# A change to a kernel

A Trainium2 kernel in Tile. Each change is traced through the code before it is run; then its result is given, and at the end why.

## The inputs

From the reference program:

~~~python
D_MODEL = 1024
BATCH = 1
SEQ = 1024
DEPTH = 2
PLE_DIM = 256
HEAD_DIM = 64
DA_HEADS = 4
DA_V = 2 * HEAD_DIM
DA_QK = DA_HEADS * 2 * HEAD_DIM
DA_WIDTH = DA_HEADS * DA_V
MLA_HEADS = 8
MLA_NOPE = 64
MLA_ROPE = 32
MLA_V = 64
MLA_Q_RANK = 256
MLA_KV_RANK = 128
MLA_WIDTH = MLA_HEADS * MLA_V
SW_HEADS = 8
SW_KV_HEADS = 2
SW_GROUP = SW_HEADS // SW_KV_HEADS
SW_WINDOW = 128
SW_WIDTH = SW_HEADS * HEAD_DIM
N_BRANCHES = 3
REL_BUCKETS = 32
REL_MAX_DIST = 128
BIAS_HEADS = DA_HEADS + SW_HEADS
Q_BLOCK = 128
ROPE_THETA = 10000.0
EPS = 1e-6
NEG = -1e30
IN_SIZES = (DA_QK, DA_QK, DA_WIDTH, DA_WIDTH,
            MLA_Q_RANK, MLA_KV_RANK, MLA_ROPE, MLA_WIDTH,
            SW_HEADS * HEAD_DIM, SW_KV_HEADS * HEAD_DIM, SW_KV_HEADS * HEAD_DIM, SW_WIDTH,
            N_BRANCHES * D_MODEL)
IN_TOTAL = sum(IN_SIZES)
kernel_name = "hybrid_diffattn_mla_swa_gated_merge"
_drawn_inputs = setup_inputs
def setup_inputs(seed: int = 0) -> dict:
    key = jax.random.key(seed)
    ks = jax.random.split(key, 24)
    f32 = jnp.float32
    def nrm(k, shape, scale):
        return jax.random.normal(k, shape, f32) * scale
    def gain(k, shape):
        return 1.0 + 0.05 * jax.random.normal(k, shape, f32)
    start = jax.random.randint(ks[2], (BATCH, 1), 0, 4096, dtype=jnp.int32)
    positions = start + jnp.arange(SEQ, dtype=jnp.int32)[None, :]
    return {
        "x": nrm(ks[0], (BATCH, SEQ, D_MODEL), 1.0),
        "p": nrm(ks[1], (DEPTH, BATCH, SEQ, PLE_DIM), 1.0),
        "positions": positions,
        "rel_bias": nrm(ks[3], (REL_BUCKETS, BIAS_HEADS), 0.3),
        "norm_pre": gain(ks[4], (DEPTH, D_MODEL)),
        "norm_post": gain(ks[5], (DEPTH, D_MODEL)),
        "w_in": nrm(ks[6], (DEPTH, D_MODEL, IN_TOTAL), D_MODEL ** -0.5),
        "da_lambda": nrm(ks[7], (DEPTH, 4, HEAD_DIM), 0.1),
        "da_subln": gain(ks[8], (DEPTH, DA_V)),
        "mla_q_norm": gain(ks[9], (DEPTH, MLA_Q_RANK)),
        "mla_w_qb": nrm(ks[10], (DEPTH, MLA_Q_RANK, MLA_HEADS * (MLA_NOPE + MLA_ROPE)), MLA_Q_RANK ** -0.5),
        "mla_kv_norm": gain(ks[11], (DEPTH, MLA_KV_RANK)),
        "mla_w_kvb": nrm(ks[12], (DEPTH, MLA_KV_RANK, MLA_HEADS * (MLA_NOPE + MLA_V)), MLA_KV_RANK ** -0.5),
        "sw_sinks": nrm(ks[13], (DEPTH, SW_HEADS), 0.5),
        "w_br_a": nrm(ks[14], (DEPTH, DA_WIDTH, D_MODEL), DA_WIDTH ** -0.5),
        "w_br_b": nrm(ks[15], (DEPTH, MLA_WIDTH, D_MODEL), MLA_WIDTH ** -0.5),
        "w_br_c": nrm(ks[16], (DEPTH, SW_WIDTH, D_MODEL), SW_WIDTH ** -0.5),
        "w_out": nrm(ks[17], (DEPTH, D_MODEL, D_MODEL), D_MODEL ** -0.5),
        "w_ple_gate": nrm(ks[18], (DEPTH, D_MODEL, D_MODEL), D_MODEL ** -0.5),
        "w_ple_proj": nrm(ks[19], (DEPTH, PLE_DIM, D_MODEL), PLE_DIM ** -0.5),
    }
def setup_inputs(seed=0):
    import zlib
    import numpy as np
    out = dict(_drawn_inputs(seed))
    spreads = {}
    factors = {'mla_q_norm': 6.614, 'mla_kv_norm': 3.902, 'sw_sinks': 8.0}
    for name, (base, spread) in spreads.items():
        noise = np.random.default_rng([zlib.crc32(name.encode()), seed]).standard_normal(out[name].shape)
        drawn = base * np.exp(spread * noise) if base else spread * noise
        out[name] = __import__('jax').numpy.asarray(drawn.astype(out[name].dtype))
    for name, factor in factors.items():
        out[name] = (out[name] * factor).astype(out[name].dtype)
    return out
~~~

## The kernel

This version passes the check below. Parts that the changes do not touch are left out, as marked.

~~~python
import math
from contextlib import ExitStack
import numpy as np
import concourse.bacc as _bacc
import concourse.bass as bass
import concourse.tile as tile
from concourse import mybir
from concourse.bass_utils import run_bass_kernel_spmd
F32 = mybir.dt.float32
F32R = mybir.dt.float32r
I32 = mybir.dt.int32
AF = mybir.ActivationFunctionType
ALU = mybir.AluOpType
AX = mybir.AxisListType
P = 128
S = 1024
D = 1024
DEPTH = 2
KT = D // P
PLE = 256
NEG = -1e30
EPS = 1e-6
FILL = (3, 2, 2, 1, 1, 5, 3)
BANKS = dict(mm=3, av=1, sc=2, tr=2)
OFF = dict(aq=0, ak=512, av=1024, az=1536, bq=2048, bkv=2304, bkr=2432, bz=2464,
           cq=2976, ck=3488, cv=3616, cz=3744, g=4256)
ROPE_INV = (
# ... lines 28 to 31 left out
TWO_PI = (6.283203125, -1.7762184143066406e-05, -5.5631971918046474e-08, -4.298538521657624e-12)
POW20_MOD = (0.3369140625, -8.803496893960983e-05)
PI_BELOW = 3.1415925
MLA_SCALE = 96.0 ** -0.5
def t5_bucket(n):
    if n < 16:
        return n
    return min(16 + int(math.log(n / 16) / math.log(8.0) * 16), 31)
def consts_main():
    c = np.zeros((P, 260), np.float32)
    c[:, 0:128] = np.eye(P, dtype=np.float32)
    q, j = np.arange(P)[:, None], np.arange(P)[None, :]
    c[:, 128:256] = np.where(j > q, np.float32(NEG), np.float32(0.0))
    for p in range(P):
        c[p, 256] = np.float32(ROPE_INV[p % 16])
    return c
class Builder:
    def __init__(self, tc, ctx, io):
        self.tc, self.nc, self.ctx, self.io = tc, tc.nc, ctx, io
        self.n = 0
    def uid(self, s):
        self.n += 1
        return f"{s}_{self.n}"
    def pool(self, name, ctx=None, **kw):
        kw.setdefault("bufs", 1)
        return (ctx or self.ctx).enter_context(self.tc.tile_pool(name=self.uid(name), **kw))
    def copy(self, eng, out, in_, scale=None):
        nc = self.nc
        if eng == "a":
# ... lines 61 to 64 left out
        else:
# ... lines 66 to 68 left out
            else:
                e.tensor_scalar(out, in_, scale, None, ALU.mult)
    def split(self, H, L, src, he="a", le="v", scale=None):
        nc = self.nc
        self.copy(he, H, src, scale)
        h = H.bitcast(F32)
        if scale is None:
            (nc.vector if le == "v" else nc.gpsimd).tensor_tensor(L, src, h, ALU.subtract)
        else:
            nc.vector.scalar_tensor_tensor(L, src, scale, h, ALU.mult, ALU.subtract)
    def keep(self, ins):
        return self.tc.keep_in_program_order(ins)
    def mm(self, ps, terms):
        n = len(terms)
        for i, (w, x) in enumerate(terms):
            self.nc.tensor.matmul(ps, w, x, start=i == 0, stop=i == n - 1)
    def setup(self):
# ... lines 86 to 92 left out
        self.ones = cp.tile([P, P], F32, name="ones")
        nc.vector.memset(self.ones, 1.0)
        self.eps = cp.tile([P, 1], F32, name="eps")
        nc.vector.memset(self.eps, EPS)
        nc.scalar.activation(pe.tile([P, 1], F32, name="root"), self.eps, AF.Sqrt)
        self.x0 = [pe.tile([P, D], F32, tag="x", bufs=8, name=self.uid("x")) for _ in range(8)]
        self.pe = pe
        cm = cp.tile([P, 260], F32, name="cm")
        pre = [cp.tile([P, 8], F32, name=f"pre{l}") for l in range(DEPTH)]
        self.pi = cp.tile([P, P], I32, name="pi")
        self.tb = pe.tile([P, 32, 12], F32, name="tb")
        self.W0 = []
        def load_x(t):
            nc.sync.dma_start(self.x0[t], io["x"][0, t * P:(t + 1) * P, :])
# ... lines 107 to 124 left out
        self.ps = self.pool("psum", space=bass.MemoryType.PSUM)
        self.dr = self.pool("dram", space=bass.MemoryType.DRAM)
        self.xT_d = self.dr.tile([D, S], F32, name="xT_d")
        self.o_d = {(l, b): self.dr.tile([512, S], F32, name=f"o_d{l}{b}")
                    for l in range(DEPTH) for b in "abc"}
        self.g_d = self.dr.tile([3 * D, S], F32, name="g_d")
        self.z_d = {(l, b): self.dr.tile([512, S], F32, name=f"z_d{l}{b}")
                    for l in range(DEPTH) for b in "abc"}
        self.bias_d = self.dr.tile([P, 12 * 384], F32, name="bias_d")
        self.rope_d = self.dr.tile([3, 16, S], F32, name="rope_d")
        self.r_d = {(l, b): self.dr.tile([n, S], F32, name=f"r_d{l}{b}")
                    for l in range(DEPTH) for b, n in (("a", 4), ("b", 8), ("c", 8))}
        self.vecs = [{"pre": pre[l]} for l in range(DEPTH)]
    def setup_vecs(self):
        nc, io, cp = self.nc, self.io, self.cp
        for l in range(DEPTH):
# ... lines 141 to 144 left out
            for nm, src, k in (("subln", io["da_subln"][l], 1), ("qn", io["mla_q_norm"][l], 2),
                               ("kvn", io["mla_kv_norm"][l], 1), ("post", io["norm_post"][l], 8)):
                t = cp.tile([P, k], F32, name=f"{nm}{l}")
# ... lines 148 to 150 left out
    def setup_lambda(self, tp):
        nc, io = self.nc, self.io
        for l in range(DEPTH):
            lm = tp.tile([P, 4, 64], F32, tag="lm", name=f"lm{l}")
# ... lines 155 to 157 left out
            pr = tp.tile([P, 2, 64], F32, tag="pr", name=f"pr{l}")
            lv = lm.rearrange("p (a b) d -> p a b d", b=2)
            nc.gpsimd.tensor_tensor(pr, lv[:, :, 0, :], lv[:, :, 1, :], ALU.mult)
            sm = tp.tile([P, 2], F32, tag="sm", name=f"sm{l}")
# ... lines 162 to 164 left out
            nlam = self.cp.tile([P, 1], F32, name=f"nlam{l}")
# ... lines 166 to 168 left out
            sub = self.cp.tile([P, 1], F32, name=f"sub{l}")
            nc.gpsimd.tensor_scalar(sub, self.vecs[l]["subln"], 1.0 - lam_init, None, ALU.mult)
            self.vecs[l]["sub"] = sub
    def setup_bias(self, tp):
# ... lines 173 to 176 left out
        G = tp.tile([P, 12, 384], F32, name="G")
# ... lines 178 to 186 left out
    def setup_trig(self, tp):
        nc, pi = self.nc, self.pi
        ang, v, k, d1, d0, a1 = (tp.tile([P, P], F32, name=n) for n in
                                 ("ang", "vv", "kk", "d1", "d0", "a1"))
        V = nc.vector
        def rnd(out, in_, step):
            m = 1.5 * 2.0 ** 23 * step
            V.tensor_scalar(out, in_, m, None, ALU.add)
            V.tensor_scalar(out, out, m, None, ALU.subtract)
        def fold(x, dc):
            for d, c in dc:
                V.scalar_tensor_tensor(x, d, -TWO_PI[c], x, ALU.mult, ALU.add)
# ... lines 199 to 218 left out
        tr = tp.tile([P, 3, P], F32, name="trig")
        sn = tp.tile([P, 2, P], F32, name="sincos")
# ... lines 221 to 226 left out
        self.cosT = self.cp.tile([P, 8, 2, 16], F32, name="cosT")
        self.sinT = self.cp.tile([P, 8, 2, 16], F32, name="sinT")
# ... lines 229 to 240 left out
    def load_raw(self, src, pool=None, bufs=2, tag="w"):
        kt, n = src.shape[0] // P, src.shape[1]
        raw = (pool or self.w).tile([P, kt, n], F32, tag=tag + "r", bufs=bufs, name=self.uid("wr"))
        self.nc.sync.dma_start(raw, src.rearrange("(k p) n -> p k n", p=P))
        return raw
    def load_w(self, src, arr=None, le="v", pool=None, bufs=2, tag="w"):
        pool = pool or self.w
        kt, n = src.shape[0] // P, src.shape[1]
        raw = self.W0.pop(0) if self.W0 else self.load_raw(src, pool, bufs, tag)
        if arr is not None:
            return arr(raw)
        H = pool.tile([P, kt, n], F32R, tag=tag + "H", bufs=bufs, name=self.uid("wH"))
        L = pool.tile([P, kt, n], F32R, tag=tag + "L", bufs=bufs, name=self.uid("wL"))
        with self.tc.high_priority():
            self.split(H, L, raw, he="a", le=le)
        return H, L
    def psum(self, tag):
        return self.ps.tile([P, 512], F32, tag=tag, bufs=BANKS[tag],
                            name=self.uid(tag))
    def group(self, ps, kts, stat, mov):
        terms = []
        for kt in range(kts):
            sH, sL = stat(kt)
            mH, mL = mov(kt)
            terms += [(sH, mH), (sH, mL), (sL, mH)]
        n = len(terms)
        for i, (w, x) in enumerate(terms):
            self.nc.tensor.matmul(ps, w, x, start=i == 0, stop=i == n - 1)
            if i % 6 == 5:
                yield
    def unit(self, W, kts, rhs, evac, c0=0, halves=(0, 1), m=P, tag="mm"):
        H, L = W
        for hf in halves:
            ps = self.psum(tag)
            yield from self.group(ps[:m], kts, lambda kt: (H[:, kt, c0:c0 + m], L[:, kt, c0:c0 + m]),
                                  lambda kt: rhs[hf][kt])
            with self.tc.high_priority():
                evac(hf, ps)
            yield
    def big_tiles(self):
        return [[tuple(self.big.tile([P, 512], F32R, tag="big", bufs=32, name=self.uid("big"))
                       for _ in range(2)) for kt in range(KT)] for hf in range(2)]
    def win(self, l, c, n=P):
        return self.io["w_in"][l][:, c:c + n]
    def later(self, *gens, front=False):
        gens = list(gens)
        if front:
            i = 1 if self.fillers and self.fillers[0] is self.started else 0
            self.fillers[i:i] = gens
        else:
            self.fillers += gens
        return gens
    def fill(self, n):
        while n > 0 and self.fillers:
            self.started = self.fillers[0]
            try:
                next(self.fillers[0])
                n -= 1
            except StopIteration:
                self.fillers.pop(0)
    def drain(self, *gens):
        if self.fillers and self.fillers[0] is self.started and self.started not in gens:
            gens = (self.started, *gens)
        for g in gens:
            for _ in g:
                pass
            if g in self.fillers:
                self.fillers.remove(g)
    @staticmethod
    def by_halves(*units):
        for hf in range(2):
            for u in units:
                for _ in range(5):
                    next(u)
        for u in units:
            next(u, None)
    def weave(self, gen, n):
        for _ in gen:
            self.fill(n)
    def sq_add(self, pool, st, src, eng="g"):
        nc = self.nc
        if st is None:
            acc = pool.tile([P, 512], F32, tag="acc", bufs=2, name=self.uid("acc"))
            nc.scalar.activation(acc, src, AF.Square)
            return acc
        sq = pool.tile([P, 512], F32, tag="sq", bufs=2, name=self.uid("sq"))
        nc.scalar.activation(sq, src, AF.Square)
        (nc.gpsimd if eng == "g" else nc.vector).tensor_tensor(st, st, sq, ALU.add)
        return st
    def rstd(self, pool, acc, n):
        nc = self.nc
        ps = self.psum("tr")
        for t in range(4):
            self.nc.tensor.matmul(ps[:, t:t + 1], acc[:, t * P:(t + 1) * P], self.ones[:, 0:1],
                             start=True, stop=True)
        st = pool.tile([P, 4], F32, tag="rs", bufs=2, name=self.uid("rs"))
        nc.scalar.activation(st, ps[:, 0:4], AF.Sqrt, bias=self.eps, scale=1.0 / n)
        nc.vector.reciprocal(st, st)
        dg = pool.tile([P, 4, P], F32, tag="dg", bufs=1, name=self.uid("dg"))
        rs = self.psum("tr")
        for t in range(4):
            nc.vector.tensor_scalar(dg[:, t], self.ident, st[:, t:t + 1], None, ALU.mult)
        for t in range(4):
            self.nc.tensor.matmul(rs[:, t * P:(t + 1) * P], self.ones, dg[:, t], start=True, stop=True)
        return rs
    def norm_split(self, pool, x, w, rs, H, L, he="a", le="v"):
        nc = self.nc
        m = pool.tile([P, 512], F32, tag="m", bufs=2, name=self.uid("m"))
        nc.vector.scalar_tensor_tensor(m, x, w, rs, ALU.mult, ALU.mult)
        self.split(H, L, m, he, le)
    def entry(self):
        nc = self.nc
        w = self.vecs[0]["pre"]
        self.hT = self.big_tiles()
        pl = self.pe
        for hf in range(2):
            xs = self.x0[hf * 4:hf * 4 + 4]
            for x in xs:
                sq = pl.tile([P, D], F32, tag="xsq", bufs=1, name=self.uid("xsq"))
                st = pl.tile([P, 2], F32, tag="xst", bufs=4, name=self.uid("xst"))
                nc.scalar.activation(sq, x, AF.Square, accum_out=st[:, 0:1])
                nc.scalar.activation(st[:, 0:1], st[:, 0:1], AF.Sqrt, bias=self.eps, scale=1.0 / D)
                nc.vector.reciprocal(st[:, 1:2], st[:, 0:1])
                nc.vector.tensor_scalar(x, x, st[:, 1:2], None, ALU.mult)
            for kt in range(KT):
                ps = self.psum("sc" if kt % 2 else "tr")
                for t in range(4):
                    self.nc.tensor.transpose(ps[:, t * P:(t + 1) * P], xs[t][:, kt * P:(kt + 1) * P],
                                        self.ident)
                H, L = self.hT[hf][kt]
                wk = w[:, kt:kt + 1]
                nc.scalar.activation(H, ps, AF.Copy, scale=wk)
                nc.vector.scalar_tensor_tensor(L, ps, wk, H.bitcast(F32), ALU.mult, ALU.subtract)
    def z_unit(self, l, b, j):
        W = self.load_w(self.win(l, OFF[b + "z"] + j * P))
        def evac(hf, ps):
            st = self.zp.tile([P, 512], F32, tag="zs", bufs=2, name=self.uid("zs"))
            self.copy("a", st, ps)
            self.nc.sync.dma_start(
                self.z_d[l, b][j * P:(j + 1) * P, hf * 512:(hf + 1) * 512], st)
        yield from self.unit(W, KT, self.hT, evac)
    def g_unit(self, l, bi, j):
        W = self.load_w(self.win(l, OFF["g"] + bi * D + j * P))
        def evac(hf, ps):
            st = self.zp.tile([P, 512], F32, tag="zs", bufs=2, name=self.uid("zs"))
            self.copy("a", st, ps)
            r0 = bi * D + j * P
            self.nc.sync.dma_start(self.g_d[r0:r0 + P, hf * 512:(hf + 1) * 512], st)
        yield from self.unit(W, KT, self.hT, evac)
    def stack_q(self, pool, l, c, tiles):
        W = self.load_w(self.win(l, c))
        def evac(hf, ps):
            sl = slice(hf * 512, hf * 512 + 512)
            for m in range(2):
                self.split(tiles[m][0:64, sl], tiles[m][64:128, sl], ps[m * 64:m * 64 + 64], scale=0.125)
        yield from self.unit(W, KT, self.hT, evac)
    def stack_k(self, pool, l, c, tiles, swapped):
        W = self.load_w(self.win(l, c))
        def evac(hf, ps):
            sl = slice(hf * 512, hf * 512 + 512)
            for m in range(2):
                self.split(tiles[m][0:64, sl], tiles[m][64:128, sl], ps[m * 64:m * 64 + 64])
                self.nc.sync.dma_start(swapped[m][0:64, sl].bitcast(F32), tiles[m][64:128, sl].bitcast(F32))
                self.nc.sync.dma_start(swapped[m][64:128, sl].bitcast(F32), tiles[m][0:64, sl].bitcast(F32))
        yield from self.unit(W, KT, self.hT, evac)
    def v_unit(self, pool, l, c, put):
        W = self.load_w(self.win(l, c))
        def evac(hf, ps):
            vT = pool.tile([P, 512], F32, tag="vT", bufs=1, name=self.uid("vT"))
            self.copy("a", vT, ps)
            tr = self.psum("tr")
            for t in range(4):
                self.nc.tensor.transpose(tr[:, t * P:(t + 1) * P], vT[:, t * P:(t + 1) * P], self.ident)
            put(hf, tr.rearrange("p (t d) -> p t d", t=4))
        yield from self.unit(W, KT, self.hT, evac)
    def put_rows(self, pool, l, b, R):
        n = R.shape[1]
        tr = self.psum("tr")
        self.nc.tensor.transpose(tr[:n, 0:P], R, self.ident)
        rt = self.zp.tile([n, P], F32, tag="rt", name=self.uid("rt"))
        self.nc.vector.tensor_copy(rt, tr[:n, 0:P])
        self.nc.sync.dma_start(self.r_d[l, b].rearrange("h (i p) -> (h i) p", p=P), rt)
    def wt_tiles(self, pool, bufs=2):
        return tuple(pool.tile([P, 512], F32R, tag=t, bufs=bufs, name=self.uid(t)) for t in ("wtH", "wtL"))
    def diag_tiles(self, pool):
        self.diag = [tuple(pool.tile([P, 512], F32R, name=self.uid("wd")) for _ in range(2))
                     for _ in range(2)]
        for t in self.diag:
            for x in t:
                self.nc.gpsimd.memset(x[:, 0:P].bitcast(F32), 0.0)
    def sw(self, l):
        nc = self.nc
        with ExitStack() as ctx:
            pl = self.pool("sw", ctx)
            sink = pl.tile([P, 8], F32, name=self.uid("sink"))
            nc.gpsimd.dma_start(sink, self.io["sw_sinks"][l:l + 1, :].to_broadcast([P, 8]))
            bias = pl.tile([P, 8, 256], F32, name=self.uid("swb"))
            nc.gpsimd.dma_start(bias, self.bias_ap(4, 8))
            pe = self.pool("swe", ctx, side="right")
            kA = [pe.tile([P, S], F32R, name=self.uid("kA")) for _ in range(2)]
            qs = [pe.tile([P, S], F32R, name=self.uid("q")) for _ in range(2)]
            kB = [pl.tile([P, S], F32R, name=self.uid("kB")) for _ in range(2)]
            qs += [pl.tile([P, S], F32R, name=self.uid("q")) for _ in range(6)]
            Vp = pl.tile([P, 2, 2, 4, P], F32R, name=self.uid("Vp"))
            self.sums = pl.tile([P, 8, 8], F32, name=self.uid("sums"))
            R = pl.tile([P, 8, 8], F32, name=self.uid("R"))
            def put(hf, tr):
                for g in range(2):
                    self.split(Vp[:, g, hf, :, 0:64], Vp[:, g, hf, :, 64:128],
                               tr[:, :, g * 64:(g + 1) * 64])
            self.by_halves(self.stack_k(pl, l, OFF["ck"], kA, kB),
                           self.stack_q(pl, l, OFF["cq"], qs[0:2]))
            self.drain(self.stack_q(pl, l, OFF["cq"] + P, qs[2:4]))
            self.drain(self.v_unit(pl, l, OFF["cv"], put))
            rest = self.later(self.stack_q(pl, l, OFF["cq"] + 2 * P, qs[4:6]),
                              self.stack_q(pl, l, OFF["cq"] + 3 * P, qs[6:8]), front=True)
            late = None
            for g in range(2):
                if g == 1:
                    self.drain(*rest)
                    if not l:
                        self.setup_vecs()
                        self.setup_lambda(pl)
                        self.setup_trig(pl)
                for i in range(8):
                    t = self.sw_tile(l, pl, g, i, bias, sink, qs, kA[g], kB[g], Vp)
                    next(t)
                    self.fill(FILL[0])
                    if late:
                        next(late, None)
                    late = t
            self.fill(FILL[0])
            next(late, None)
            nc.vector.reciprocal(R, self.sums)
            self.put_rows(pl, l, "c", R.rearrange("p h i -> p (h i)"))
            self.fill(FILL[5])
    def sw_tile(self, l, pl, g, i, bias, sink, qs, kA, kB, Vp):
        nc = self.nc
        v = self.vecs[l]
        k0 = 0 if i else P
        w = 256 - k0
        nk = w // P
        pss, mx = [], pl.tile([P, 4], F32, tag="mx", bufs=4, name=self.uid("mx"))
        for c in range(2):
            ps = self.psum("sc").rearrange("p (h k) -> p h k", h=2)
            for hh in range(2):
                q = qs[g * 4 + c * 2 + hh][:, i * P:(i + 1) * P]
                sl = slice((i - 1) * P + k0, (i + 1) * P)
                self.mm(ps[:, hh, k0:], [(q, kA[:, sl]), (q, kB[:, sl])])
            h0 = g * 4 + c * 2
            nc.vector.tensor_tensor(ps[:, :, k0:], ps[:, :, k0:], bias[:, h0:h0 + 2, k0:], ALU.add)
            nc.vector.tensor_reduce(mx[:, 2 * c:2 * c + 2], ps[:, :, k0:], AX.X, ALU.max)
            pss.append(ps)
        sk = sink[:, g * 4:g * 4 + 4]
        st = pl.tile([P, 3, 4], F32, tag="st", bufs=4, name=self.uid("st"))
        nm, sm, es = st[:, 0], st[:, 1], st[:, 2]
        nc.vector.tensor_tensor(mx, mx, sk, ALU.max)
        nc.vector.tensor_scalar(nm, mx, -1.0, None, ALU.mult)
        nc.vector.tensor_tensor(es, sk, mx, ALU.subtract)
        nc.scalar.activation(es, es, AF.Exp)
        e = pl.tile([P, 4, 256], F32, tag="e", bufs=3, name=self.uid("e"))
        for h in range(4):
            nc.scalar.activation(e[:, h, k0:], pss[h // 2][:, h % 2, k0:], AF.Exp,
                                 bias=nm[:, h:h + 1], accum_out=sm[:, h:h + 1])
        nc.vector.tensor_tensor(self.sums[:, g * 4:g * 4 + 4, i], sm, es, ALU.add)
        yield
        terms = []
        for kk in range(nk):
            tr = self.psum("tr")
            for h in range(4):
                self.nc.tensor.transpose(tr[:, h * P:(h + 1) * P], e[:, h, k0 + kk * P:k0 + (kk + 1) * P],
                                    self.ident)
            H, L = self.wt_tiles(pl, 3)
            self.split(H, L, tr)
            t = i - nk + 1 + kk
            vp = Vp[:, g, t // 4, t % 4, :]
            terms += [(vp, H), (vp, L)]
        av = self.psum("sc" if i % 2 else "av")
        self.mm(av, terms)
        o = self.fold_halves(pl, av, 512)
        nc.sync.dma_start(
            self.o_d[l, "c"][g * 256:(g + 1) * 256, i * P:(i + 1) * P].rearrange("(h d) q -> d h q", d=64),
            o.rearrange("p (h q) -> p h q", h=4))
    def fold_halves(self, pl, av, n):
        lo = self.zp.tile([64, n], F32, tag="o", bufs=2, name=self.uid("lo"))
        self.copy("a", lo, av[64:128, :n])
        self.nc.vector.tensor_tensor(lo, av[0:64, :n], lo, ALU.add)
        return lo
    def bias_ap(self, h0, n):
        b = self.bias_d
        return bass.AP(tensor=b.tensor, offset=b.offset + h0 * 384 + 127,
                       ap=[[12 * 384 - 1, P], [384, n], [1, 256]])
    @staticmethod
    def chunks(n):
        if n <= 512:
            return [(0, n)]
        a = max(n - 512, 256)
        return [(0, a), (a, n - a)]
    def rows(self, pl, n, terms, near, sums):
        nc = self.nc
        ch = self.chunks(n)
        st = pl.tile([P, 2], F32, tag="st", bufs=8, name=self.uid("st"))
        pss = []
        for c, (k0, w) in enumerate(ch):
            ps = self.psum("sc")
            self.mm(ps[:, :w], [(q, k[:, k0:k0 + w]) for q, k in terms])
            near(ps, k0, w)
            nc.vector.tensor_reduce(st[:, c:c + 1], ps[:, :w], AX.X, ALU.max, negate=len(ch) == 1)
            pss.append(ps)
        if len(ch) == 2:
            nc.vector.tensor_reduce(st[:, 0:1], st[:, 0:2], AX.X, ALU.max, negate=True)
        e = pl.tile([P, S], F32, tag="e", bufs=4, name=self.uid("e"))
        for c, (k0, w) in enumerate(ch):
            nc.scalar.activation(e[:, k0:k0 + w], pss[c][:, :w], AF.Exp, bias=st[:, 0:1],
                                 accum_out=sums[:, c:c + 1])
        return e
    def weighted(self, pl, ws, b, vterms):
        nc = self.nc
        terms = []
        av = self.av = self.psum("av")
        self.square_sums(av)
        def add(last):
            for i, (w, x) in enumerate(terms):
                self.nc.tensor.matmul(av[:, 0:256], w, x, start=self.first and not i,
                            stop=last and i == len(terms) - 1)
            self.first = self.first and not terms
            terms.clear()
        self.first = True
        for kp in range(b + 1):
            tr = self.psum("tr")
            if kp == b:
                self.diag.reverse()
            H, L = self.diag[0] if kp == b else self.wt_tiles(pl)
            for a in range(2):
                kt = 2 * kp + 1 - a
                for q in range(2):
                    if kt <= 2 * b + q:
                        self.nc.tensor.transpose(tr[:, (2 * a + q) * P:(2 * a + q + 1) * P],
                                       ws[q][:, kt * P:(kt + 1) * P], self.ident)
            z = P if kp == b else 0
            self.split(H[:, z:], L[:, z:], tr[:, z:])
            add(False)
            for a in (1, 0):
                kt = 2 * kp + 1 - a
                terms += vterms(kt, H[:, a * 256:(a + 1) * 256], L[:, a * 256:(a + 1) * 256])
            yield
        add(True)
    def square_sums(self, ps):
        if self.squares:
            sq, ms = self.squares
            for q in range(2):
                self.nc.tensor.matmul(ps[:, 256 + q:257 + q], sq[:, q * P:(q + 1) * P],
                                      self.ones[:, 0:1], start=True, stop=True)
            self.nc.vector.tensor_copy(ms, ps[:, 256:258])
            self.squares = None
    def da(self, l):
        nc = self.nc
        v = self.vecs[l]
        with ExitStack() as ctx:
            pl = self.pool("da", ctx)
            bias = pl.tile([P, 4, 256], F32, name=self.uid("dab"))
            nc.sync.dma_start(bias, self.bias_ap(0, 4))
            heads = []
            self.diag_tiles(pl)
            s0 = pl.tile([P, 4, 8], F32, name=self.uid("s0"))
            ms = pl.tile([P, 4, 8], F32, name=self.uid("ms"))
            self.s0, self.ms = s0, ms
            def prep(h):
                t = {}
                for nm in ("q", "kA", "kB"):
                    t[nm] = [pl.tile([P, S], F32R, tag=f"{nm}{m}", bufs=2, name=self.uid(nm))
                             for m in range(2)]
                for nm in ("VH", "VL"):
                    t[nm] = pl.tile([P, 8, P], F32R, tag=nm, bufs=2, name=self.uid(nm))
                def put(hf, tr):
                    sl = slice(hf * 4, hf * 4 + 4)
                    self.split(t["VH"][:, sl], t["VL"][:, sl], tr)
                heads.append(t)
                return (self.stack_k(pl, l, OFF["ak"] + h * P, t["kA"], t["kB"]),
                        self.stack_q(pl, l, OFF["aq"] + h * P, t["q"]),
                        self.v_unit(pl, l, OFF["av"] + h * P, put))
            for g in prep(0):
                self.weave(g, 1)
            late = iter(())
            for h in range(4):
                nxt = []
                for b in range(4):
                    late = self.da_block(l, pl, h, b, heads[h], bias, late)
                    if not b and h < 3:
                        nxt = self.later(*prep(h + 1), front=True)
                self.drain(*nxt)
            self.weave(late, FILL[1])
            self.square_sums(self.psum("av"))
            f = lambda t: t.rearrange("p h i -> p (h i)")
            s0, ms = f(s0), f(ms)
            nc.vector.reciprocal(s0, s0)
            nc.vector.tensor_tensor(ms, ms, s0, ALU.mult)
            nc.vector.tensor_tensor(ms, ms, s0, ALU.mult)
            nc.scalar.activation(ms, ms, AF.Sqrt, bias=self.eps, scale=1.0 / P)
            nc.vector.reciprocal(ms, ms)
            nc.vector.tensor_tensor(ms, ms, s0, ALU.mult)
            self.put_rows(pl, l, "a", ms)
            self.fill(FILL[6])
    def da_block(self, l, pl, h, b, t, bias, late):
        nc = self.nc
        nlam = self.vecs[l]["nlam"]
        ws = []
        for i in (2 * b, 2 * b + 1):
            n = (i + 1) * P
            es = []
            def near(ps, k0, w):
                a = max(n - 256, k0)
                if a < k0 + w:
                    nc.vector.tensor_tensor(ps[:, a - k0:w], ps[:, a - k0:w],
                                            bias[:, h, a - n + 256:k0 + w - n + 256], ALU.add)
            sm = pl.tile([P, 6], F32, tag="sm", bufs=4, name=self.uid("sm"))
            for m in range(2):
                q = t["q"][m][:, i * P:(i + 1) * P]
                es.append(self.rows(pl, n, [(q, t["kA"][m]), (q, t["kB"][m])], near,
                                    sm[:, 2 * m:2 * m + 2]))
                if not m:
                    next(late, None)
                    self.fill(FILL[2])
            e0, e1 = es
            s0 = self.s0[:, h, i:i + 1]
            if n > 512:
                nc.vector.tensor_tensor(s0, sm[:, 0:1], sm[:, 1:2], ALU.add)
                nc.vector.tensor_tensor(sm[:, 2:3], sm[:, 2:3], sm[:, 3:4], ALU.add)
            else:
                nc.gpsimd.tensor_copy(s0, sm[:, 0:1])
            nc.vector.reciprocal(sm[:, 4:5], sm[:, 2:3])
            nc.vector.scalar_tensor_tensor(sm[:, 5:6], sm[:, 4:5], nlam, s0, ALU.mult, ALU.mult)
            nc.vector.scalar_tensor_tensor(
                e0[:, :n], e1[:, :n], sm[:, 5:6], e0[:, :n], ALU.mult, ALU.add)
            ws.append(e0)
            next(late, None)
            self.fill(FILL[1])
        self.weave(late, FILL[2])
        def vterms(kt, H, L):
            return [(t["VH"][:, kt], H), (t["VH"][:, kt], L), (t["VL"][:, kt], H)]
        def rest():
            yield from self.weighted(pl, ws, b, vterms)
            o = self.zp.tile([P, 256], F32, tag="o", bufs=2, name=self.uid("o"))
            av = self.av
            self.copy("a", o, av[:, :256])
            sq = pl.tile([P, 256], F32, tag="sq", bufs=2, name=self.uid("sq"))
            nc.scalar.activation(sq, av[:, :256], AF.Square)
            self.squares = sq, self.ms[:, h, 2 * b:2 * b + 2]
            nc.sync.dma_start(self.o_d[l, "a"][h * P:(h + 1) * P, b * 256:(b + 1) * 256], o)
        return rest()
    def mla(self, l):
        nc, io = self.nc, self.io
        v = self.vecs[l]
        with ExitStack() as ctx:
            pl = self.pool("mla", ctx)
            kH = [pl.tile([P, S], F32R, name=self.uid("kH")) for _ in range(2)]
            kL = [pl.tile([P, S], F32R, name=self.uid("kL")) for _ in range(2)]
            cq = [[tuple(pl.tile([P, 512], F32R, name=self.uid("cq")) for _ in range(2))
                   for _ in range(2)] for _ in range(2)]
            ckv = [[tuple(pl.tile([P, 512], F32R, name=self.uid("ckv")) for _ in range(2))]
                   for _ in range(2)]
            tq = pl.tile([P, S], F32, name=self.uid("tq"))
            nc.gpsimd.memset(tq[0:64], MLA_SCALE)
            for c, r0 in ((2, 64), (2, 80), (0, 96), (1, 112)):
                nc.sync.dma_start(tq[r0:r0 + 16], self.rope_d[c])
            pq = pl
            with ExitStack() as c2:
                self.mla_entry(l, self.pool("mlan", c2), kH, kL, cq, ckv)
            pl = self.pool("mlah", ctx)
            self.diag_tiles(pl)
            heads = {}
            sums = pl.tile([P, 8, 8, 2], F32, name=self.uid("sums"))
            nc.gpsimd.memset(sums, 0.0)
            self.sums = sums
            def prep(h):
                def arr(raw):
                    H = self.w.tile([P, 2, P], F32R, tag="wH", bufs=2, name=self.uid("wH"))
                    L = self.w.tile([P, 2, P], F32R, tag="wL", bufs=2, name=self.uid("wL"))
                    with self.tc.high_priority():
                        for d0, s0, n in ((0, 0, 96), (96, 80, 16), (112, 64, 16)):
                            self.split(H[:, :, d0:d0 + n], L[:, :, d0:d0 + n], raw[:, :, s0:s0 + n])
                    return H, L
                W = self.load_w(io["mla_w_qb"][l][:, h * 96:(h + 1) * 96], arr)
                qH, qL = (pq.tile([P, S], F32R, tag=t, bufs=2, name=self.uid(t)) for t in ("qH", "qL"))
                def evac_q(hf, ps):
                    sl = slice(hf * 512, hf * 512 + 512)
                    m = pq.tile([P, 512], F32, tag="m", bufs=1, name=self.uid("m"))
                    nc.vector.tensor_tensor(m, ps, tq[:, sl], ALU.mult)
                    self.split(qH[:, sl], qL[:, sl], m)
                yield from self.unit(W, 2, cq, evac_q)
                heads.setdefault(h, {})["q"] = qH, qL
            def prep_kv(h):
                u = h % 2
                vp = pl.tile([P, 8, P], F32R, tag="vp", bufs=2, name=self.uid("vp"))
                def evac_kv(hf, ps):
                    sl = slice(hf * 512, hf * 512 + 512)
                    vT = pl.tile([P, 512], F32, tag="vT", name=self.uid("vT"))
                    self.copy("a", vT, ps)
                    self.split(kH[u][0:64, sl], kL[u][0:64, sl], vT[0:64], le="g")
                    tr = self.psum("tr")
                    for t in range(4):
                        self.nc.tensor.transpose(tr[:, t * 64:(t + 1) * 64], vT[64:128, t * P:(t + 1) * P],
                                            self.ident[64:128, 64:128])
                    t4 = slice(hf * 4, hf * 4 + 4)
                    self.split(vp[:, t4, 0:64], vp[:, t4, 64:128],
                               tr[:, 0:256].rearrange("p (t d) -> p t d", t=4))
                W = self.load_w(io["mla_w_kvb"][l][:, h * P:(h + 1) * P])
# ... lines 748 to 762 left out
            R = pl.tile([P, 8, 8], F32, name=self.uid("R"))
# ... lines 764 to 766 left out
    def mla_entry(self, l, p2, kH, kL, cq, ckv):
        nc = self.nc
        v = self.vecs[l]
        N = 416
        WH = p2.tile([P, KT, N], F32R, name=self.uid("WH"))
        WL = p2.tile([P, KT, N], F32R, name=self.uid("WL"))
        for c in range(4):
            sl = slice(2 * c, 2 * c + 2)
            raw = self.w.tile([P, 2, N], F32, tag="wr", bufs=2, name=self.uid("wr"))
# ... lines 776 to 779 left out
        for hf in range(2):
            raws = []
            st = p2.tile([P, 2, 4], F32, tag="st", bufs=2, name=self.uid("st"))
            for t in range(4):
# ... lines 784 to 788 left out
                r = p2.tile([P, 512], F32, tag="raw", bufs=5, name=self.uid("raw"))
                nc.vector.tensor_copy(r[:, :N], ps[:, :N])
                sq = p2.tile([P, 256], F32, tag="sq", bufs=2, name=self.uid("sq"))
# ... lines 792 to 795 left out
                rot = p2.tile([P, 2, 32], F32, tag="rot", bufs=2, name=self.uid("rot"))
# ... lines 797 to 810 left out
            for j in range(4):
# ... lines 812 to 814 left out
                if j < 3:
                    H, L = cq[hf][j] if j < 2 else ckv[hf][0]
# ... lines 817 to 819 left out
                else:
                    sl = slice(hf * 512, hf * 512 + 512)
                    for u in range(2):
                        self.split(kH[u][64:128, sl], kL[u][64:128, sl], tr[64:128])
    def mla_block(self, l, pl, h, b, q, k, vp, late):
        nc = self.nc
        ws = []
        for i in (2 * b, 2 * b + 1):
            n = (i + 1) * P
            def near(ps, k0, w):
                if k0 + w == n:
                    nc.vector.tensor_tensor(ps[:, w - P:w], ps[:, w - P:w], self.cmask, ALU.add)
# ... lines 832 to 837 left out
        def vterms(kt, H, L):
            return [(vp[:, kt], H), (vp[:, kt], L)]
        def rest():
            yield from self.weighted(pl, ws, b, vterms)
            o = self.fold_halves(pl, self.av, 256)
            nc.sync.dma_start(self.o_d[l, "b"][h * 64:(h + 1) * 64, b * 256:(b + 1) * 256], o)
        return rest()
    def merge(self, l):
        nc, io = self.nc, self.io
        v = self.vecs[l]
        with ExitStack() as ctx:
            pl = self.pool("merge", ctx)
            y = [[pl.tile([P, 512], F32, name=self.uid("y")) for _ in range(KT)] for _ in range(2)]
            while self.fillers:
                self.drain(self.fillers[0])
            for bi, b in enumerate("abc"):
                if b == "b":
                    og = [[tuple(self.big.tile([P, 512], F32R, tag="big", bufs=32, name=self.uid("og"))
                                 for _ in range(2)) for _ in range(4)] for _ in range(2)]
                else:
                    og = [[tuple(pl.tile([P, 512], F32R, tag=t, bufs=8, name=self.uid(t))
# ... lines 859 to 864 left out
                for j in range(KT):
                    if j % 2 == 0:
                        W = self.load_w(io["w_br_" + b][l][:, j * P:(j + 2) * P])
                    r0 = bi * D + j * P
                    s = pl.tile([P, S], F32, tag="sig", bufs=4, name=self.uid("sig"))
                    nc.sync.dma_start(s, self.g_d[r0:r0 + P, :])
                    nc.scalar.activation(s, s, AF.Sigmoid)
                    def evac(hf, ps):
                        yy, sh = y[hf][j], s[:, hf * 512:(hf + 1) * 512]
                        if b == "a":
                            nc.vector.tensor_tensor(yy, ps, sh, ALU.mult)
                            return
                        nc.vector.tensor_tensor(sh, ps, sh, ALU.mult)
                        if b == "b":
                            nc.gpsimd.tensor_tensor(yy, sh, yy, ALU.add)
                        else:
                            nc.vector.tensor_tensor(yy, sh, yy, ALU.add)
                            self.split(*self.yT[hf][j], yy)
# ... lines 883 to 885 left out
    def gated(self, l, pl, b, hf, j, out):
        nc = self.nc
        src = (slice(j * P, (j + 1) * P), slice(hf * 512, (hf + 1) * 512))
        o = pl.tile([P, 512], F32, tag="o", bufs=3, name=self.uid("o"))
        z = pl.tile([P, 512], F32, tag="z", bufs=3, name=self.uid("z"))
        nc.sync.dma_start(o, self.o_d[l, b][src])
        nc.sync.dma_start(z, self.z_d[l, b][src])
        rb = pl.tile([P, 512], F32, tag="rb", bufs=3, name=self.uid("rb"))
# ... lines 894 to 898 left out
        sg = pl.tile([P, 512], F32, tag="sg", bufs=3, name=self.uid("sg"))
# ... lines 900 to 907 left out
    def tail(self, l):
        nc, io = self.nc, self.io
        v = self.vecs[l]
        with ExitStack() as ctx:
            pl = self.pool("tail", ctx)
            pT = [[tuple(pl.tile([P, 512], F32R, name=self.uid("pT")) for _ in range(2))
                   for _ in range(2)] for _ in range(2)]
            def load_p(hf):
                pt = pl.tile([P, 4, PLE], F32, tag="pt", name=self.uid("pt"))
                nc.sync.dma_start(
                    pt, io["p"][l, 0, hf * 512:(hf + 1) * 512, :].rearrange("(t p) d -> p t d", p=P))
                for kt in range(2):
                    tr = self.psum("tr")
                    for t in range(4):
                        self.nc.tensor.transpose(tr[:, t * P:(t + 1) * P], pt[:, t, kt * P:(kt + 1) * P],
                                            self.ident)
                    self.split(*pT[hf][kt], tr)
            xn = [[pl.tile([P, 512], F32, name=self.uid("xn")) for _ in range(KT)] for _ in range(2)]
# ... lines 926 to 928 left out
            for hf in range(2):
                acc, xs = None, []
                if not l:
                    for t in range(4):
                        x = px.tile([P, D], F32, tag="x", bufs=4, name=self.uid("x"))
# ... lines 934 to 936 left out
                for j in range(KT):
                    W = self.load_w(io["w_out"][l][:, j * P:(j + 1) * P], le="v")
                    def evac(h_, ps):
                        nonlocal acc
                        nc.vector.tensor_copy(xn[hf][j], ps)
                        acc = self.sq_add(pl, acc, ps, "v" if j == KT - 1 else "g")
# ... lines 943 to 946 left out
                for j in range(KT):
                    x = xn[hf][j]
                    if l:
                        xo = px.tile([P, 512], F32, tag="xo", bufs=3, name=self.uid("xo"))
# ... lines 951 to 965 left out
            def put_out(hf, j):
                for t in range(4):
                    tr = self.psum("tr")
                    for kk in range(4):
                        self.nc.tensor.transpose(tr[:, kk * P:(kk + 1) * P],
                                       xn[hf][j + kk][:, t * P:(t + 1) * P], self.ident)
                    ot = pl.tile([P, 512], F32, tag="ot", bufs=4, name=self.uid("ot"))
                    self.copy("av"[t % 2], ot, tr)
                    r0 = hf * 512 + t * P
                    nc.sync.dma_start(io["out"][r0:r0 + P, j * P:(j + 4) * P], ot)
                    yield
            for hf in range(2):
                acc = None
                for j in range(KT):
                    if j % 4 == 0:
                        Wp = self.load_w(io["w_ple_proj"][l][:, j * P:(j + 4) * P], pool=pl, tag="p", bufs=1)
                    W = self.load_w(io["w_ple_gate"][l][:, j * P:(j + 1) * P], le="v")
                    x = xn[hf][j]
                    sg = pl.tile([P, 512], F32, tag="sg", bufs=2, name=self.uid("sg"))
                    def evac_p(h_, ps):
                        self.pp = ps
                    def evac_g(h_, ps):
                        nc.scalar.activation(sg, ps, AF.Sigmoid)
# ... lines 989 to 1025 left out
def program(tc, **io):
    with ExitStack() as ctx:
        Builder(tc, ctx, io).build()
NAMES = ("x", "p", "positions", "rel_bias", "norm_pre", "norm_post", "w_in", "da_lambda", "da_subln",
         "mla_q_norm", "mla_w_qb", "mla_kv_norm", "mla_w_kvb", "sw_sinks", "w_br_a", "w_br_b", "w_br_c",
         "w_out", "w_ple_gate", "w_ple_proj")
def kernel(**inputs):
    arrays = {n: np.ascontiguousarray(np.asarray(inputs[n])) for n in NAMES}
    arrays["cm"] = consts_main()
    nc = _bacc.Bacc("TRN2", target_bir_lowering=False, num_devices=1)
    io = {n: nc.dram_tensor(n, a.shape, mybir.dt.from_np(a.dtype), kind="ExternalInput").ap()
          for n, a in arrays.items()}
    io["out"] = nc.dram_tensor("out_0_dram", (S, D), F32, kind="ExternalOutput").ap()
    with tile.TileContext(nc) as tc:
        program(tc, **io)
    r = run_bass_kernel_spmd(nc, [arrays], core_ids=[0])
    return r.results[0]["out_0_dram"].reshape(1, S, D)
~~~

## The check

Each version is built for the chip and then run in the instruction-level simulator with its race detector on. The run must end, and the outputs must be finite and agree with the reference within bounds. A version can fail by a data race, a semaphore race, a deadlock, NaN or inf, wrong values, a read of memory that it has not written, or a refusal by the build. The simulator fills memory that was never written with NaN and refuses most reads of bytes that still belong to an earlier tile. Tile gives a tile its slot at its first write; tiles of one tag take their slots in the order in which the code first writes them, while other ready work may be reordered; a deadlock over slots is found when the kernel is built. The race detector takes semaphore waits and drains, with what follows from them, as order. Queue order serves between TensorE's matmuls and transposes, except in the row-tile case below; on another engine it does not order a compute instruction's write after an earlier compute instruction's read, whatever the distance. It also counts as data races, when nothing orders them, two engines on one PSUM bank and 32-partition quadrant, reads included; two matmuls from different row tiles of one tiling mode into one bank and quadrant; and two Pool instructions in which different Q7 cores both read or both write the same 16 partitions, the cores being counted from each operand's start partition. A wait on an engine's compute instruction covers its earlier compute instructions. Most reads of SBUF or PSUM bytes last written under another tensor's name are refused, padding included.

## Change 1, to the kernel above

~~~diff
--- before.py
+++ after.py
@@ -392,16 +392,19 @@
         def evac(hf, ps):
             sl = slice(hf * 512, hf * 512 + 512)
             for m in range(2):
-                self.split(tiles[m][0:64, sl], tiles[m][64:128, sl], ps[m * 64:m * 64 + 64], scale=0.125)
+                a, b = slice(m * 64, m * 64 + 64), slice(64 - m * 64, 128 - m * 64)
+                self.split(tiles[m][a, sl], tiles[m][b, sl], ps[a], scale=0.125)
         yield from self.unit(W, KT, self.hT, evac)
-    def stack_k(self, pool, l, c, tiles, swapped):
+    def stack_k(self, pool, l, c, tiles, low, both=False):
         W = self.load_w(self.win(l, c))
         def evac(hf, ps):
             sl = slice(hf * 512, hf * 512 + 512)
             for m in range(2):
-                self.split(tiles[m][0:64, sl], tiles[m][64:128, sl], ps[m * 64:m * 64 + 64])
-                self.nc.sync.dma_start(swapped[m][0:64, sl].bitcast(F32), tiles[m][64:128, sl].bitcast(F32))
-                self.nc.sync.dma_start(swapped[m][64:128, sl].bitcast(F32), tiles[m][0:64, sl].bitcast(F32))
+                a, b = slice(m * 64, m * 64 + 64), slice(64 - m * 64, 128 - m * 64)
+                lo = low[m] if both else low
+                self.split(tiles[m][a, sl], lo[a, sl], ps[a])
+                for t in (tiles[m], lo) if both else (tiles[m],):
+                    self.nc.sync.dma_start(t[b, sl].bitcast(F32), t[a, sl].bitcast(F32))
         yield from self.unit(W, KT, self.hT, evac)
     def v_unit(self, pool, l, c, put):
         W = self.load_w(self.win(l, c))
@@ -448,7 +451,7 @@
                 for g in range(2):
                     self.split(Vp[:, g, hf, :, 0:64], Vp[:, g, hf, :, 64:128],
                                tr[:, :, g * 64:(g + 1) * 64])
-            self.by_halves(self.stack_k(pl, l, OFF["ck"], kA, kB),
+            self.by_halves(self.stack_k(pl, l, OFF["ck"], kA, kB, both=True),
                            self.stack_q(pl, l, OFF["cq"], qs[0:2]))
             self.drain(self.stack_q(pl, l, OFF["cq"] + P, qs[2:4]))
             self.drain(self.v_unit(pl, l, OFF["cv"], put))
@@ -481,12 +484,15 @@
         w = 256 - k0
         nk = w // P
         pss, mx = [], pl.tile([P, 4], F32, tag="mx", bufs=4, name=self.uid("mx"))
+        pair = [self.psum("sc").rearrange("p (h k) -> p h k", h=2) for c in range(2)]
+        sl = slice((i - 1) * P + k0, (i + 1) * P)
+        for x in range(2):
+            hs = [(c, (x + c) % 2) for c in range(2)]
+            self.two([pair[c][:, hh, k0:] for c, hh in hs],
+                     [qs[g * 4 + c * 2 + hh][:, i * P:(i + 1) * P] for c, hh in hs],
+                     [kA[:, sl]] * 2, kB[:, sl], [hh for _, hh in hs])
         for c in range(2):
-            ps = self.psum("sc").rearrange("p (h k) -> p h k", h=2)
-            for hh in range(2):
-                q = qs[g * 4 + c * 2 + hh][:, i * P:(i + 1) * P]
-                sl = slice((i - 1) * P + k0, (i + 1) * P)
-                self.mm(ps[:, hh, k0:], [(q, kA[:, sl]), (q, kB[:, sl])])
+            ps = pair[c]
             h0 = g * 4 + c * 2
             nc.vector.tensor_tensor(ps[:, :, k0:], ps[:, :, k0:], bias[:, h0:h0 + 2, k0:], ALU.add)
             nc.vector.tensor_reduce(mx[:, 2 * c:2 * c + 2], ps[:, :, k0:], AX.X, ALU.max)
@@ -554,6 +560,42 @@
             nc.scalar.activation(e[:, k0:k0 + w], pss[c][:, :w], AF.Exp, bias=st[:, 0:1],
                                  accum_out=sums[:, c:c + 1])
         return e
+    def two(self, pss, qs, ks, low, at=(0, 1)):
+        nc = self.nc
+        for ps, q, k in zip(pss, qs, ks):
+            nc.tensor.matmul(ps, q, k, start=True, stop=False)
+        for ps, q, m in zip(pss, qs, at):
+            a = slice(m * 64, m * 64 + 64)
+            nc.tensor.matmul(ps, q[a], low[a], start=False, stop=True)
+    def two_rows(self, pl, n, qs, kA, kL, near, sums):
+        nc = self.nc
+        ch = [(0, n)]
+        if n > 512:
+            b = max(n - 512, 256)
+            ch = [(0, n - b), (n - b, b)]
+        w = ch[0][1]
+        pss = [[self.psum("sc")] for _ in range(2)]
+        sts = [pl.tile([P, 2], F32, tag="st", bufs=8, name=self.uid("st")) for _ in range(2)]
+        self.two([p[0][:, :w] for p in pss], qs, [x[:, :w] for x in kA], kL[:, :w])
+        for m in range(2):
+            near(pss[m][0], 0, w)
+            nc.vector.tensor_reduce(sts[m][:, 0:1], pss[m][0][:, :w], AX.X, ALU.max, negate=len(ch) == 1)
+        for m in range(2):
+            st = sts[m]
+            if len(ch) == 2:
+                k0, w1 = ch[1]
+                ps = self.psum("sc")
+                a = slice(m * 64, m * 64 + 64)
+                self.mm(ps[:, :w1], [(qs[m], kA[m][:, k0:n]), (qs[m][a], kL[a, k0:n])])
+                near(ps, k0, w1)
+                nc.vector.tensor_reduce(st[:, 1:2], ps[:, :w1], AX.X, ALU.max)
+                nc.vector.tensor_reduce(st[:, 0:1], st[:, 0:2], AX.X, ALU.max, negate=True)
+                pss[m].append(ps)
+            e = pl.tile([P, S], F32, tag="e", bufs=4, name=self.uid("e"))
+            for c, (k0, w) in enumerate(ch):
+                nc.scalar.activation(e[:, k0:k0 + w], pss[m][c][:, :w], AF.Exp, bias=st[:, 0:1],
+                                     accum_out=sums[m][:, c:c + 1])
+            yield e
     def weighted(self, pl, ws, b, vterms):
         nc = self.nc
         terms = []
@@ -607,16 +649,17 @@
             self.s0, self.ms = s0, ms
             def prep(h):
                 t = {}
-                for nm in ("q", "kA", "kB"):
+                for nm in ("q", "kA"):
                     t[nm] = [pl.tile([P, S], F32R, tag=f"{nm}{m}", bufs=2, name=self.uid(nm))
                              for m in range(2)]
+                t["kL"] = pl.tile([P, S], F32R, tag="kL", bufs=2, name=self.uid("kL"))
                 for nm in ("VH", "VL"):
                     t[nm] = pl.tile([P, 8, P], F32R, tag=nm, bufs=2, name=self.uid(nm))
                 def put(hf, tr):
                     sl = slice(hf * 4, hf * 4 + 4)
                     self.split(t["VH"][:, sl], t["VL"][:, sl], tr)
                 heads.append(t)
-                return (self.stack_k(pl, l, OFF["ak"] + h * P, t["kA"], t["kB"]),
+                return (self.stack_k(pl, l, OFF["ak"] + h * P, t["kA"], t["kL"]),
                         self.stack_q(pl, l, OFF["aq"] + h * P, t["q"]),
                         self.v_unit(pl, l, OFF["av"] + h * P, put))
             for g in prep(0):
@@ -654,13 +697,12 @@
                     nc.vector.tensor_tensor(ps[:, a - k0:w], ps[:, a - k0:w],
                                             bias[:, h, a - n + 256:k0 + w - n + 256], ALU.add)
             sm = pl.tile([P, 6], F32, tag="sm", bufs=4, name=self.uid("sm"))
-            for m in range(2):
-                q = t["q"][m][:, i * P:(i + 1) * P]
-                es.append(self.rows(pl, n, [(q, t["kA"][m]), (q, t["kB"][m])], near,
-                                    sm[:, 2 * m:2 * m + 2]))
-                if not m:
-                    next(late, None)
-                    self.fill(FILL[2])
+            two = self.two_rows(pl, n, [x[:, i * P:(i + 1) * P] for x in t["q"]], t["kA"], t["kL"],
+                                near, [sm[:, 0:2], sm[:, 2:4]])
+            es.append(next(two))
+            next(late, None)
+            self.fill(FILL[2])
+            es.append(next(two))
             e0, e1 = es
             s0 = self.s0[:, h, i:i + 1]
             if n > 512:
~~~

### Trace

1. Hunks in order.
- `stack_q`: for m=1 the high half goes to partitions 64:128 and the low half to 0:64; tiles `tiles[m]`, PSUM tag mm.
- `stack_k`: new parameters `low, both`; the high part is written at `a`, the residual at `lo[a]`, and DMAs duplicate `a` into `b`.
- `sw`: the call gets `both=True`.
- `sw_tile`: both `sc` tiles are made first as `pair`, and the matmuls go through `self.two` in two trips.
- New `two` and `two_rows`: 64-row matmuls, PSUM tag `sc`, tiles `st` (bufs 8) and `e` (bufs 4).
- `da.prep`: `kB0`/`kB1` go, one `kL` (bufs 2) comes.
- `da_block`: `two_rows` replaces two calls of `rows`, with `late` and `fill(FILL[2])` between its two yields.

2. Layout of q. For m=0, a=0:64, b=64:128, so `tiles[0]` is (qH, qL). For m=1, a=64:128, b=0:64, so `tiles[1]` holds qL in 0:64 and qH in 64:128. The split runs `scalar_tensor_tensor(L, src, scale, h, ...)` with `src` in PSUM at partition 64 and `h` in SBUF at partition 64. Only one tensor input comes from PSUM and one from SBUF, so the pairing is legal, and the output at another start partition is a form that the old code also used (ps[64:128] to the tile's 0:64). Nothing wrong in the layout.

3. Layout of k. `self.split(tiles[m][a, sl], lo[a, sl], ps[a])` puts kH_m and kL_m on rows `a`; the DMA copies kH_m into rows `b`. In `da`, `low` is one tile: rows 0:64 receive kL_0 and rows 64:128 kL_1, so all 128 rows of both 512-column halves are written. In `sw`, `both=True` gives each `kB[m]` its own residual in both halves. Are all rows written before a read? Yes: `a` by split, `b` by DMA, for hf 0 and 1, and Tile sets the waits.

4. Arithmetic. The full matmul gives (qH+qL)·kH. The second takes `q[a]` with a=m*64, which is qH for both m, times `low[a]`, kL_m. The sum lacks only qL·kL, a product of two residuals. In `sw`, index `g*4+c*2+hh` has parity hh, the m of `stack_q`, and `at` is hh. The high half sits at hh*64 as read. Values agree to the precision of the other three-term groups.

5. Row tiles in `sw_tile`. Trip x=0: hs=[(0,0),(1,1)]: full to pair[0] h0, full to pair[1] h1, rows 0:64 to pair[0] h0, rows 64:128 to pair[1] h1. Trip x=1: hs=[(0,1),(1,0)]: full to pair[0] h1, full to pair[1] h0, rows 64:128 to pair[0] h1, rows 0:64 to pair[1] h0. Adjacent row tiles hit different banks. Is the rows 0:64 matmul of x=0 unordered against the rows 64:128 matmul of x=1, both in pair[0]? Two full-array matmuls stand between them, one into pair[0] itself. A full matmul is not a different row tile of the same mode, so queue order serves from the first tile to the full one and from that to the second. The chain holds if the detector composes order, which the check's wording on waits "with what follows" suggests but does not spell out for this case. A small risk remains.

6. Flags in that bank. The Trainium skill's PSUM page says that a start matmul clears the has_written bits of the whole bank over the quadrants written. In pair[0], h0 gets start and then its accumulate in x=0, and only afterwards does h1 start in x=1. No open group is cleared. For i=0, k0=128, w=128 and `sl` is 0:128; for i=7, k0=0 and `sl` is 768:1024. Both are in bounds.

7. `sc` slots in `sw_tile`. `BANKS = dict(mm=3, av=1, sc=2, tr=2)` is unchanged: eight banks, two under `sc`. `pair` takes both. Their last readers are the four Exp of the same tile, which need only `pair`, `bias` and `sink`. The older tile's `av` on `sc` for odd i is first written after these Exp in code order and folded straight away. Nothing there needs a third live slot.

8. `two_rows`, first trips. b=0, i=0: n=128, ch=[(0,128)]. `pss = [[self.psum("sc")] for _ in range(2)]` gives tiles A (m=0) and B (m=1), filling the two slots. Each gets a full matmul, a row tile matmul, `near`, and a negated max; then Exp reads A, `yield`, Exp reads B. Both slots come free without any third tile. i=3 has n=512 and still one chunk.

9. `two_rows`, middle trip. b=2, i=4: n=640>512, b=max(128,256)=256, ch=[(0,384),(384,256)]. A and B are written with columns 0:384 and hold both `sc` slots. What else reads A? `nc.scalar.activation(e[:, k0:k0 + w], pss[m][c][:, :w], AF.Exp, bias=st[:, 0:1], ...)` with m=0, c=0. B has the same reader for m=1, later still.

10. Then for m=0, `ps = self.psum("sc")` asks for tile C, first written by `self.mm(ps[:, :w1], ...)`. Can C find a slot? It needs A or B released. A is released after its Exp. That Exp takes bias `st[:, 0:1]`, written last by `tensor_reduce(st[:, 0:1], st[:, 0:2], ..., negate=True)`, which reads `st[:, 1:2]`, produced by the reduce over C. So A's release waits on C, and C waits on A's slot.

11. Could B free one instead? B's Exp needs the m=1 bias, which needs tile D of tag `sc`, written after C in code order. D lacks a slot for the same reason. Could the Exp on A run earlier with the chunk's own max in `st`? No: its read follows the second and third reduces in the code, and the dependency holds it there. Reordering other ready work frees neither slot, because no other tile holds one.

12. Contrast with `rows`: one call held two chunk tiles, finished both Exp, and only then did the second call ask for more. The peak was two. Here the peak is three: A, B, C. The cycle arises on the first i=4 of the first DA head and again for i=5 to 7. i=7 gives n=1024, ch=[(0,512),(512,512)].

13. Remaining places. `st` bufs 8 and `e` bufs 4 allow two per row-block, as before. In `da`, four k tags become three, so SBUF use falls. The rebinding of `k0, w` inside the Exp loop is harmless, since the m=1 pass uses `ch[1]` and `w1`. Deciding lines of `mla_block` are left out, but this finding does not depend on them.

14. Weighing. The `sc` cycle is certain on every schedule once n exceeds 512, and a deadlock over slots is found when the kernel is built, ahead of any run in which the row tile question of step 5 could matter. The forecast is a deadlock over the two `sc` PSUM slots in `two_rows`.

Verdict before the run: it deadlocks (chance of passing: 3 in 100).

### Result

The version deadlocked.

~~~text
DeadlockException: Deadlock detected!
Tile sc_477_2638 (needed by I-2639, InstMatmult from kernel.py::84) is waiting for a slot of tag 'sc' of pool 'psum_15' (bufs=2); all of that tag's slots are held by sc_473_2628, sc_474_2629.
Tile vT_537_2991 (needed by I-2992, InstTensorCopy from kernel.py::62) is waiting for a slot of tag 'vT' of pool 'da_370' (bufs=1); all of that tag's slots are held by vT_534_2957.
Tile kA_574_3163 (needed by I-3271, InstTensorCopy from kernel.py::62) is waiting for a slot of tag 'kA0' of pool 'da_370' (bufs=2); all of that tag's slots are held by kA_380_2022, kA_444_2506.
Tile mm_629_3404 (needed by I-3405, InstMatmult from kernel.py::268) is waiting for a slot of tag 'mm' of pool 'psum_15' (bufs=3); all of that tag's slots are held by mm_536_2966, mm_594_3225, mm_602_3277.
Tile wH_681_3699 (needed by I-3701, InstTensorCopy from kernel.py::62) is waiting for a slot of tag 'wH' of pool 'w_3' (bufs=2); all of that tag's slots are held by wH_627_3400, wH_662_3597.
Tile wr_757_4067 (needed by I-4068, InstDMACopy from kernel.py::244) is waiting for a slot of tag 'wr' of pool 'w_3' (bufs=2); all of that tag's slots are held by wr_680_3697, wr_722_3888.
If the tiles on a line above must be live at the same time, raise bufs= for their tag or give some of them another tag.
  line 1081, in kernel: with tile.TileContext(nc) as tc:
~~~

## Trying a fix

Steps 9 to 11 found it: sc_473 and sc_474 are A and B in two_rows, and sc_477, first written by I-2639 at line 84, is C. The other lines are likely queued behind it. C and D need banks outside sc; tr, released between generator yields, has them.

~~~diff
--- before.py
+++ after.py
@@ -585,5 +585,5 @@
             if len(ch) == 2:
                 k0, w1 = ch[1]
-                ps = self.psum("sc")
+                ps = self.psum("tr")
                 a = slice(m * 64, m * 64 + 64)
                 self.mm(ps[:, :w1], [(qs[m], kA[m][:, k0:n]), (qs[m][a], kL[a, k0:n])])
~~~

A and B fill sc, and C and D each take a tr slot that waits on no later code: every printed tr tile is emptied before its generator yields. BANKS stays at eight and e keeps four slots, which the earlier transposes free for n over 512. The remaining risk is step 5, the two row tiles of one sw_tile bank with full matmuls between them, plus interactions in left-out code. A pass is more likely than not. Chance of passing: 80 in 100.

The patched version failed with a data race.

~~~text
PsumBankConflict: PSUM bank conflict (core 0): PE WRITE(sc_124_671) and the earlier PE WRITE(sc_124_671) both use PSUM bank 2, partitions 0-31, and nothing orders them: the earlier instruction is PE instruction #263 and engine PE is only synchronized with PE instructions through #232. PSUM collision: two Tensor Engine matmuls from different row tiles (stationary operands at SBUF partitions 0 and 64, tiling mode 64x128) write the same PSUM bank quadrant (partitions 0-127 and 0-127) without ordering. The PE array runs different row tiles of one tiling mode concurrently; on trn2 this is NRT error 1004 (PSUM_COLLISION) at 4 or more fp32 columns per matmul and silently wrong sums at 1-2 columns. Order the two with a semaphore wait, or put them on different banks. (neuron-cc's scheduler fences such pairs, in a pass concourse does not run; Tile serializes the accesses to each PSUM bank.)
[cut]
~~~

### A second try, on top of the first

The first fault is gone: the build ended, and the race detector now shows the one behind it, the risk of step 5. The message sets two PE writes of sc_124_671 against each other, in bank 2, with stationary operands at SBUF partitions 0 and 64 in mode 64x128. PE is synchronized only through #232, while the earlier write is #263. In sw_tile, (x + c) % 2 sends both parities into each pair tile: pair[0] gets rows 0:64 then 64:128, pair[1] the reverse. To the race detector the full matmuls between do not order them. A repair must leave one row tile per bank. With pair[c] holding heads 2 * x + c, all its low terms use rows c * 64, so bias, mx and Exp indices must follow. In two_rows each tile already has one m.

~~~diff
--- before.py
+++ after.py
@@ -488,13 +488,13 @@
         sl = slice((i - 1) * P + k0, (i + 1) * P)
         for x in range(2):
-            hs = [(c, (x + c) % 2) for c in range(2)]
-            self.two([pair[c][:, hh, k0:] for c, hh in hs],
-                     [qs[g * 4 + c * 2 + hh][:, i * P:(i + 1) * P] for c, hh in hs],
-                     [kA[:, sl]] * 2, kB[:, sl], [hh for _, hh in hs])
+            self.two([pair[c][:, x, k0:] for c in range(2)],
+                     [qs[g * 4 + x * 2 + c][:, i * P:(i + 1) * P] for c in range(2)],
+                     [kA[:, sl]] * 2, kB[:, sl])
+        bv = bias.rearrange("p (a b) k -> p a b k", b=2)
+        mv = mx.rearrange("p (a b) -> p a b", b=2)
         for c in range(2):
             ps = pair[c]
-            h0 = g * 4 + c * 2
-            nc.vector.tensor_tensor(ps[:, :, k0:], ps[:, :, k0:], bias[:, h0:h0 + 2, k0:], ALU.add)
-            nc.vector.tensor_reduce(mx[:, 2 * c:2 * c + 2], ps[:, :, k0:], AX.X, ALU.max)
+            nc.vector.tensor_tensor(ps[:, :, k0:], ps[:, :, k0:], bv[:, g * 2:g * 2 + 2, c, k0:], ALU.add)
+            nc.vector.tensor_reduce(mv[:, :, c], ps[:, :, k0:], AX.X, ALU.max)
             pss.append(ps)
         sk = sink[:, g * 4:g * 4 + 4]
@@ -507,5 +507,5 @@
         e = pl.tile([P, 4, 256], F32, tag="e", bufs=3, name=self.uid("e"))
         for h in range(4):
-            nc.scalar.activation(e[:, h, k0:], pss[h // 2][:, h % 2, k0:], AF.Exp,
+            nc.scalar.activation(e[:, h, k0:], pss[h % 2][:, h // 2, k0:], AF.Exp,
                                  bias=nm[:, h:h + 1], accum_out=sm[:, h:h + 1])
         nc.vector.tensor_tensor(self.sums[:, g * 4:g * 4 + 4, i], sm, es, ALU.add)
~~~

Each pair bank now takes full matmuls and one row tile only, rows 0:64 or 64:128, and a reused bank waits for its Exp readers. Head h sits at pair[h % 2], slot h // 2, and bias, maximum and Exp agree on that. The new risks are the strided view of mx and a further row tile pair in the cut part of the message or at a slot reuse, tr included. A pass stays likely. Chance of passing: 84 in 100.

The patched version passed the check.

The run confirms the two patches together; neither was passed alone, and the patched version was not run on a chip. It cures the cycle and the row tile conflict and keeps the change. It gives up `tr` room: the second chunks share its two slots with the transposes. "C and D need banks outside sc" holds for C only: once C has one, A's Exp frees an `sc` slot for D. "A repair must leave one row tile per bank" is too strict as well: the second message also allows a semaphore wait between the two. No other printed place needs mending.

## Why change 1 failed

A tile waits while all slots of its tag are held, so at least one holder must come free without that tile; here the last readers of both A and B waited on C, B's through D. The rule comes from the first message. Before the change `rows` held at most two `sc` tiles and finished its Exp before the next call.

The first try's run showed a second fault. Two matmuls from different row tiles of one tiling mode may not write one PSUM bank and quadrant unordered. The Trainium skill's page on PSUM says that the hardware does not arbitrate such writes, and the check's own rule leaves queue order out across row tiles. To the race detector, full matmuls between the two do not supply the order. Before the change the score matmuls of `sw_tile` used all 128 rows, so queue order served. With one head parity per bank the two row tiles of a trip still go to different banks, and no bank sees both within one tile.

On a chip. The build stops while the instructions are being ordered, so no program exists and nothing reaches a chip.

The trace in hindsight. The forecast of a deadlock was right, and steps 9 to 11 decided it. The first message also bears out step 12's peak of three and shows that step 7's use of both slots in `sw_tile` did not block. Step 5 left open whether full matmuls between two row tiles chain their order, and called it a small risk. The first try's run settled that against the chain: it was a second fault, hidden only because the build stopped first. Step 13 noted that `mla_block` is partly left out and did not rest on it. The patched version needed both repairs.

To carry over. When two calls that each held their PSUM tiles in turn are merged so that both first tiles are live together, count the live tiles per tag at the largest chunk count, and check that at least one holder can be released without the tile still to be allocated. When matmuls are cut to row tiles, also keep different row tiles of one tiling mode out of one PSUM bank and quadrant, or order them with a wait or an explicit drain, since to the race detector full matmuls between two of them do not order them.
